# A change to a kernel

A Trainium2 kernel in raw Bass. Each change is traced through the code before it is run; then its result is given, and at the end why.

## The inputs

From the reference program:

~~~python
D_MODEL = 1024
BATCH = 1
SEQ = 1024
DEPTH = 2
DEC_BATCH = 8
DEC_SEQ = 4
PAST_LEN = 4096
PAGE_SIZE = 128
N_MIXERS = 2
HEAD_DIM = 64
A_HEADS = 12
A_KV_HEADS = 4
A_GROUP = A_HEADS // A_KV_HEADS
WINDOW = 128
BLOCK = 128
W_BUF = min(WINDOW, PAST_LEN)
B_WIDTH = 768
B_GROUPS = 4
B_GROUP_DIM = B_WIDTH // B_GROUPS
CHUNK = 128
X_HEADS = 4
X_WIDTH = X_HEADS * HEAD_DIM
N_MEM = 256
D_FF = 2816
CONV_W = 3
N_A = (DEPTH + 1) // 2
N_B = DEPTH // 2
A_Q = A_HEADS * HEAD_DIM
A_KV = A_KV_HEADS * HEAD_DIM
A_IN = A_Q + 2 * A_KV + X_WIDTH
A_OUT = A_Q + X_WIDTH
B_IN = 2 * B_WIDTH + X_WIDTH
B_OUT = B_WIDTH + X_WIDTH
EPS = 1e-6
NEG = -1e30
kernel_name = 'swa_sink_gmlp_chunk_memattn_convffn_step'
~~~

The reference program's inputs, by name, type and shape:

~~~text
x_prompt: float32 [1, 1024, 1024]
x_sample: float32 [8, 4, 1024]
cache_win_k: float32 [1, 8, 128, 4, 64]
cache_win_v: float32 [1, 8, 128, 4, 64]
cache_mem_k: float32 [2, 8, 256, 4, 64]
cache_mem_v: float32 [2, 8, 256, 4, 64]
state_conv: float32 [2, 8, 2, 2816]
mem_prompt: float32 [1, 256, 1024]
norm1_g: float32 [2, 1024]
norm2_g: float32 [2, 1024]
mem_norm_g: float32 [2, 1024]
w_in_a: float32 [1, 1024, 1536]
q_norm_a: float32 [1, 64]
k_norm_a: float32 [1, 64]
sinks_a: float32 [1, 12]
w_out_a: float32 [1, 1024, 1024]
w_in_b: float32 [1, 1024, 1792]
v_norm_b: float32 [1, 768]
w_s_b: float32 [1, 4, 128, 128]
b_s_b: float32 [1, 4, 128]
w_out_b: float32 [1, 1024, 1024]
w_mem_kv: float32 [2, 1024, 512]
xq_norm: float32 [2, 64]
xk_norm: float32 [2, 64]
w_ffn_in: float32 [2, 1024, 5632]
conv_w: float32 [2, 3, 2816]
conv_b: float32 [2, 2816]
w_down: float32 [2, 2816, 1024]
~~~

## The kernel

This version passes the check below. Parts that the changes do not touch are left out, as marked.

~~~python
from contextlib import ExitStack
import concourse.bass as bass
from concourse import mybir
F32 = mybir.dt.float32
F32R = mybir.dt.float32r
ACT = mybir.ActivationFunctionType
ALU = mybir.AluOpType
AX = mybir.AxisListType.X
P = 128
D_MODEL = 1024
KD = D_MODEL // P
SEQ = 1024
DEC_BATCH = 8
DEC_SEQ = 4
TS = DEC_BATCH * DEC_SEQ
T = TS + SEQ
NCH = 3
CH = T // NCH
BLOCK = 128
NB = SEQ // BLOCK
HD = 64
A_KV = 4
N_MEM = 256
# ... lines 24 to 27 left out
N_MEMU = 8
IN_A, IN_B, OUT_U = 12, 14, 8
FFN_UNITS = 3 * NF
R_INA = 0
# ... lines 32 to 36 left out
S_INA = N_MEMU
# ... lines 38 to 43 left out
SEL_ALL = 10
ALL_ROW = 20
NSEL = 11
N_SSQ = (KD - 1) * NCH
# ... lines 48 to 60 stand in the diff
    return s_i, q % NCH, 6 + q % 2, parts[q - 2] if q >= 2 else None, for_tiles
def spreads_at(slot):
# ... lines 63 to 72 left out
def item_pairs(layer):
    out = [("mem", p, 2 * b) for p in range(2) for b in range(NB // 2)]
    if layer == 0:
        out += [("swa", q, 2 * b) for q in range(6) for b in range(NB // 2)]
    return out
# ... lines 78 to 84 stand in the diff
ACT_STEPS = ({1: "window exp", 2: "memory exp", 3: "window turn", 4: "new turn", 5: "memory turn",
# ... lines 86 to 98 left out
def hybrid_step(nc, d, o, slopes):
    ctx = ExitStack()
    with ctx:
        cursor = [(nc.sbuf_base + 31) // 32 * 32]
        def size(shape):
            n = 4
            for s in shape[1:]:
                n *= s
            return (n + 31) // 32 * 32
        def put(name, shape, dt=F32):
            t = nc.alloc_sbuf_tensor_at(name, shape, dt, offset=cursor[0])
            cursor[0] += size(shape)
            return t
        def sem(name):
            return ctx.enter_context(nc.semaphore(name))
        x = put("x", [P, KD, T])
        raw = put("raw", [P, 2, D_MODEL])
        w_hi = put("w_hi", [P, 2, D_MODEL], F32R)
        w_lo = put("w_lo", [P, 2, D_MODEL], F32R)
        ident = put("ident", [P, P])
        sel = put("sel", [P, NSEL, 32])
        gain = put("gain", [P, 6, KD])
        hgain = put("hgain", [P, 6])
        qgain = put("qgain", [P, 3])
# ... lines 123 to 134 left out
        cursor[0] = state_at
        mem_root_t = put("mem_root_t", [32, N_MEM])
        cursor[0] = state_out_at
        mem_rstd = put("mem_rstd", [32, N_MEM])
        cursor[0] = state_end
# ... lines 140 to 144 left out
        r_at = cursor[0]
        cursor[0] = h_at
        s_k = put("s_k", [P, 2, DEC_BATCH, KEYS_S])
# ... lines 148 to 152 left out
        sp_pad = put("sp_pad", [P, 5, 256])
        assert cursor[0] <= r_at
        cursor[0] = r_at
        z = put("z", [P, IN_B, T])
        assert cursor[0] <= r_at + 50688 + 9216
# ... lines 158 to 165 stand in the diff
        z_sq = put("z_sq", [P, 2, T])
        hole_at = cursor[0]
# ... lines 168 to 195 stand in the diff
        cursor[0] = keep_at
# ... lines 197 to 202 left out
        cursor[0] = gate_at
        vn_tok = put("vn_tok", [P, 2, 768])
        mixed = put("mixed", [P, 2, 6 * P])
        cursor[0] = gate_at
# ... lines 207 to 209 left out
        cursor[0] = end_b
# ... lines 211 to 213 left out
        cursor[0] = r_at
# ... lines 215 to 222 left out
        top = nc.sbuf_usable_end // 32 * 32
        cursor[0] = top - (2 * size([P, T]) + size([P, 4, CH]) + 2 * size([P, CH]))
        assert cursor[0] >= mix_at, (cursor[0], mix_at)
        ssq = put("ssq", [P, T])
# ... lines 227 to 234 stand in the diff
        ps = ctx.enter_context(nc.psum_tensor("ps", [P, 8, 512], F32))
        def banks(b, n, width):
            return ps[:, b:b + n, :].rearrange("p b n -> p (b n)")[:, 0:width]
        consts = sem("consts_landed")
        consts2 = sem("sel_t_landed")
# ... lines 240 to 243 left out
        raw_landed = [sem(f"raw_landed{s}") for s in range(2)]
        hi_cut = sem("hi_cut")
        prepped = sem("units_prepared")
        proj = sem("chunks_projected")
        freed = [sem(f"chunks_taken{s}") for s in range(2)]
        squared = sem("squares_written")
        squared_x = sem("x_squares_written")
        ssq_added = sem("squares_added")
# ... lines 252 to 257 stand in the diff
        h_ready = sem("h_low_parts")
        outs = sem("outputs_written")
        state_stored = sem("conv_state_written")
        neg = sem("constants_derived")
        v_stored = sem("window_v_stored")
        n_out = [0]
        mem_sqd, mem_add, mem_st, mem_root, mem_rs, mem_bc = (sem(f"mem_{n}") for n in
            ("squared", "squares_added", "stat", "root", "rstd", "spread"))
        mem_hc, mem_hr = (sem(f"mem_h_{n}") for n in ("high", "ready"))
        mem_rbt, mem_stored = sem("mem_rstd_of_tokens_written"), sem("mem_v_stored")
        mem_kn, mem_vt = sem("mem_k_normed"), sem("mem_v_turned")
        mem_vd = sem("mem_v_taken")
        mem_ksq = sem("mem_k_squared")
        mem_proj, mem_taken = sem("mem_projected"), sem("mem_projections_taken")
        mx = []
# ... lines 273 to 294 left out
        @block.sync
# ... lines 296 to 302 stand in the diff
            load_front(0)
            load_x(0, slice(0, KD // 2), 0)
            sp.dma_start(gain[:, :, :], d["gain"]).then_inc(gain_landed, 16)
# ... lines 306 to 346 left out
        def _(pool):
# ... lines 348 to 392 left out
            for l in range(2):
# ... lines 394 to 398 left out
                def make_bias(ij):
                    i, j = ij // 3, ij % 3
                    for half in range(2):
                        pool.tensor_scalar(bias[:, ij % 2, half, :], nd_p[:, :], float(slopes[6 * i + 3 * half + j]),
                                           1.0, ALU.mult, ALU.mult).then_inc(m["bias_made"], 1)
# ... lines 404 to 411 left out
                def sample_step(step):
                    if step == "window norm":
# ... lines 414 to 417 left out
                        ins.then_inc(m["s_normed"], 1)
                    if step == "memory norm":
# ... lines 420 to 434 stand in the diff
                    sample_step(step_of(POOL_STEPS, l, it))
# ... lines 436 to 452 left out
        def _(pe):
# ... lines 454 to 463 left out
            def chunk(slot, ws, c, ks, landed):
                t0 = c * CH
                products(ps[:, 3 * slot + c, 0:CH],
# ... lines 467 to 473 stand in the diff
                    if early is not None:
                        early(c)
                    if cut is not None:
# ... lines 477 to 484 stand in the diff
                pe.wait_ge(ssq_added, N_SSQ * w)
# ... lines 486 to 505 left out
            def x_squares(ks):
                for k in ks:
# ... lines 508 to 514 stand in the diff
            def mem_unit(n, r, u):
                l, bank = r // 4, 3 * ((u + 1) % 2) + r % 2
# ... lines 517 to 544 left out
            def memory_step(u):
                if u == 2:
                    pe.wait_ge(mem_ksq, 4)
                    for t in range(4):
                        mm = pe.matmul(ps[0:32, 7, 0:N_MEM], sel[:, t, :], mk_sq[:, t, :], start=(t == 0),
                                       stop=(t == 3))
# ... lines 551 to 567 stand in the diff
                                              mv_t[:, 2 * l + t, kc * P:(kc + 1) * P], ident[:, :])
                    mm.then_inc(mem_vt, 1)
            def mixer_stats(l, m, idx, first, last):
                zs = z_sq if l == 0 else z_sq1
                if l == 1 and idx == 2:
                    pe.wait_ge(m["z_sq_added"], 5)
                else:
                    pe.wait_ge(m["z_sq"], idx + 1)
                for c in range(NCH):
# ... lines 577 to 582 stand in the diff
                    for par in range(2):
                        for c in range(4):
                            b = 2 * c + par
                            mm = pe.matmul(out[32 * c:32 * c + 32], stationary[:, 32 * b:32 * b + 32], moving(b),
# ... lines 587 to 592 stand in the diff
                    for j in range(3):
# ... lines 594 to 663 left out
            def prompt_attention(l):
# ... lines 665 to 668 left out
                def scores(n):
                    kind, q, b = item(l, n)
                    if n >= 2:
                        pe.wait_ge(m["ready"] if item(l, n - 2)[0] == "swa" else m["exped"], n - 1)
                    q0 = TS + b * BLOCK
                    for part in range(2):
                        for half in range(2):
                            rows, lanes = slice(64 * half, 64 * half + 64), slice(64 * part, 64 * part + 64)
                            out = ps[lanes, 2 * (n % 2) + half]
                            if kind == "swa":
                                w0, w1 = max(BLOCK if b == 0 else 0, 64 * part), 192 + 64 * part
                                keys = z[rows, 6 + q // 3, q0 - BLOCK + w0:q0 - BLOCK + w1]
                            else:
                                w0, w1 = 0, 256
                                keys = mem_k[rows, 2 * l + q, :]
                            tile = q if kind == "swa" else mem_tile(l, q)
                            mm = pe.matmul(out[:, w0:w1], z[rows, tile, q0 + 64 * part:q0 + 64 * part + 64], keys,
                                           start=True, stop=True)
                    mm.then_inc(m["scored"], 1)
# ... lines 688 to 693 stand in the diff
# ... lines 694 to 698 left out
                def values(n):
# ... lines 700 to 704 left out
                    for kc in range(kc0, 2):
                        for half in range(2):
# ... lines 707 to 713 left out
                            mm = pe.matmul(ps[64 * half:64 * half + 64, 6, o0:o0 + P], vals, pt[:, n % 2, at:at + P],
# ... lines 715 to 721 stand in the diff
                        turn(2 * (it - 2))
                        turn(2 * (it - 2) + 1)
                    if it < M:
                        scores(2 * it + 1)
# ... lines 726 to 731 stand in the diff
                tiles = [("s", 0)] + [("p", b) for b in range(NB)]
# ... lines 733 to 765 left out
            for l in range(2):
# ... lines 767 to 769 left out
                if l == 0:
                    front()
                    for n, (kind, q) in enumerate(FRONT):
                        if n >= 2 and kind == "in":
# ... lines 774 to 786 stand in the diff
                                mem_spread()
                else:
                    first_units(2 * l, s0, r0 // 2)
                    for u in range(2, nu):
                        def after(c):
                            for q in spreads_at(NCH * (u - (IN_B - 3)) + c):
                                s_i, cq, bank, need, _ = spread_b(q)
                                pe.wait_ge(m["z_rstd"], 1)
                                if need is not None:
                                    pe.wait_ge(m["z_normed"], need)
                                rows = slice(32 * cq, 32 * cq + 32)
                                pe.matmul(ps[:, bank, 0:CH], sel_t[rows, s_i, :], rstd[rows, :], start=True,
                                          stop=True).then_inc(m["z_spread"], 1)
                        unit(s0 + u, (r0 + u) // 2, u % 2, after=after if u >= IN_B - 3 else None)
                        if u in (2, 3):
# ... lines 802 to 841 stand in the diff
# ... lines 842 to 884 left out
        def _(act):
            def scopy(out, in_):
                return act.activation(out, in_, ACT.Copy)
# ... lines 888 to 942 left out
            for e in range(KD * NCH):
                if e in X_LANDS:
                    act.wait_ge(x_landed[X_LANDS.index(e)], 16)
# ... lines 946 to 948 left out
# ... lines 949 to 955 stand in the diff
# ... lines 956 to 977 left out
            def memory_step(u):
                if u == 2:
                    act.wait_ge(mem_st, 2)
                    act.activation(mem_root_t[:, :], ps[0:32, 7, 0:N_MEM], ACT.Sqrt, bias=cols[0:32, 0:1],
                                   scale=1.0 / HD).then_inc(mem_root, 1)
                if u in (5, 6):
# ... lines 984 to 990 stand in the diff
            def sample_step(l, step):
# ... lines 992 to 1028 left out
            def prompt_attention(l):
# ... lines 1030 to 1032 left out
                def exps(n):
                    kind, q, b = item(l, n)
                    act.wait_ge(m["ready"], n + 1)
                    if n >= RING:
                        act.wait_ge(m["pturned"], n - RING + 1)
                    w0 = BLOCK if kind == "swa" and b == 0 else 0
                    for half in range(2):
                        if kind == "swa":
                            dst, src, sign = se[:, n % RING, half, w0:257], s_raw[:, n % 2, half, w0:257], -1.0
                        else:
                            dst, src, sign = se[:, n % RING, half, 0:256], ps[:, 2 * (n % 2) + half, 0:256], 1.0
                        ins = act.activation(dst, src, ACT.Exp, bias=st[:, n % 4, 0, half:half + 1], scale=sign,
                                             accum_out=st[:, n % 4, 1, half:half + 1])
                    ins.then_inc(m["exped"], 1)
# ... lines 1047 to 1055 left out
                def cut(e):
                    c, k = e // KD, CUT_ORDER[l][e % KD]
                    if e == 0:
                        act.wait_ge(m["s_pv_taken"], 2 if l == 0 else 1)
                        if l == 1:
                            act.wait_ge(m["gate_mult"], NB + 1)
                    if k >= 6:
                        act.wait_ge(m["o_taken"], 4 * (k - 5))
                    elif l == 0:
# ... lines 1065 to 1077 stand in the diff
                            cut(e)
# ... lines 1079 to 1141 left out
            for l in range(2):
# ... lines 1143 to 1150 left out
                for n, (kind, u) in enumerate(FRONT if l == 0 else [("in", v) for v in range(IN_B)]):
# ... lines 1152 to 1173 left out
                    if t in tiles:
# ... lines 1175 to 1179 left out
                        if l == 1 and u >= 2:
                            slot = 0 if u == 2 else 1
                            act.wait_ge(m["z_stat"], min(u - 1, 2))
                            if u >= 4:
# ... lines 1184 to 1205 stand in the diff
                    act.dma_start(o["chunk_p"], z[:, 6:12, T - BLOCK:T]).then_inc(outs, 16)
                    act.dma_start(o["chunk_s"], z[:, 6:12, 0:TS]).then_inc(outs, 16)
# ... lines 1208 to 1258 left out
        def _(dve):
            TT, TSC, STT = dve.tensor_tensor, dve.tensor_scalar, dve.scalar_tensor_tensor
# ... lines 1261 to 1309 left out
            def memory_step(u):
                if u == 2:
                    dve.wait_ge(mem_root, 2)
                    dve.reciprocal(mem_rstd[:, :], mem_root_t[:, :]).then_inc(mem_rs, 1)
                if u in (3, 4):
                    dve.wait_ge(mem_bc, 2 * (u - 3) + 3)
                    for t in range(2 * (u - 3), 2 * (u - 3) + 2):
                        STT(out=mem_k[:, t, :], in0=mem_k[:, t, :], scalar=hgain[:, 4 + t // 2:5 + t // 2],
                            in1=ps[:, 7, (t % 2) * N_MEM:(t % 2 + 1) * N_MEM], op0=ALU.mult, op1=ALU.mult) \
                            .then_inc(mem_kn, 1)
            def fill(l, pad, tile):
                m = mx[l]
                qv = q_pad[:, pad].rearrange("p i (c u r) -> p i c u r", c=4, u=4)
                for i in range(2):
                    for half in range(2):
                        rows = slice(64 * half, 64 * half + 64)
                        at = (2 * i + half) * DEC_SEQ
                        ins = dve.tensor_copy(qv[rows, i, :, 0:4:3, at:at + DEC_SEQ],
                                              z[rows, tile(i), 0:TS].rearrange("p (c b t) -> p c b t", c=4, b=2))
                return ins
            def sample_step(l, step):
# ... lines 1331 to 1358 left out
                def outputs(tiles):
# ... lines 1360 to 1367 left out
                    ins.then_inc(m["s_pv_taken"], 1)
                if step == "first outputs":
                    dve.wait_ge(m["s_o_turned"], 1)
                    outputs(range(4))
# ... lines 1372 to 1394 stand in the diff
                    if n >= 4:
# ... lines 1396 to 1421 left out
                def scale(n):
                    dve.wait_ge(m["exped"], n + 1)
                    dve.reciprocal(st[:, n % 4, 2, :], st[:, n % 4, 1, :]).then_inc(m["recip"], 1)
                def out(p):
# ... lines 1426 to 1428 left out
                    dve.tensor_copy(z[:, q if kind == "swa" else mem_tile(l, q), t0:t0 + 2 * BLOCK],
                                    ps[:, 6, 0:2 * BLOCK]).then_inc(m["o_taken"], 1)
                def low(e):
                    c, k = e // KD, CUT_ORDER[l][e % KD]
                    cs = slice(c * CH, (c + 1) * CH)
# ... lines 1434 to 1440 stand in the diff
                        out(it - 3)
                    if it < M:
                        top(2 * it)
                    if 1 <= it <= M:
# ... lines 1445 to 1450 stand in the diff
                            low(e)
# ... lines 1452 to 1506 left out
                def scale(f, s):
                    dve.wait_ge(silued[l], f + 1)
                    dve.wait_ge(consts, 16 * NCONST)
                    TT(c_buf[:, s], c_buf[:, s], rb[:, :], ALU.mult).then_inc(c_scaled[l], 1)
# ... lines 1511 to 1560 left out
            for l in range(2):
                m = mx[l]
                tiles = stat_tiles(l)
# ... lines 1564 to 1569 stand in the diff
                        take_mem(u)
                        if n + 2 < len(FRONT):
                            low_front(n + 2)
                        if u == 3:
# ... lines 1574 to 1579 stand in the diff
                        cs = slice(c * CH, (c + 1) * CH)
                        TT(z[:, unit_tiles(l)[u], cs], ps[:, 3 * (u % 2) + c, 0:CH], rb[:, cs], ALU.mult) \
# ... lines 1582 to 1587 stand in the diff
                                dve.wait_ge(m["z_spread"], q + 1)
# ... lines 1589 to 1598 left out
                    if l == 1 and u == IN_B - 4:
                        dve.wait_ge(m["z_root"], 1)
                        dve.reciprocal(rstd[:, :], root[:, :]).then_inc(m["z_rstd"], 1)
                    if l == 0 and 1 <= n < len(FRONT) - 2:
# ... lines 1603 to 1623 stand in the diff
                    for q in range(NB + 1):
# ... lines 1625 to 1694 left out
    tiles = lambda v: v.reshape(-1, P).T
    twice = lambda v: np.concatenate([v, v])
    gain = np.stack([tiles(a[n][l]) for n in ("norm1_g", "norm2_g", "mem_norm_g") for l in range(2)], 1)
    hgain = np.stack([twice(v) for v in (a["q_norm_a"][0], a["k_norm_a"][0], a["xq_norm"][0], a["xq_norm"][1],
                                         a["xk_norm"][0], a["xk_norm"][1])], 1)
# ... lines 1700 to 1715 left out
    sel_t = np.tile(sel.transpose(2, 1, 0), (3, 1, 1))
# ... lines 1717 to 1725 left out
    ws = a["w_s_b"][0]
# ... lines 1727 to 1782 left out
~~~

## The check

Each version is built for the chip and then run in the instruction-level simulator with its race detector on. The run must end, and the outputs must be finite and agree with the reference within bounds. A version can fail by a data race, a semaphore race, a deadlock, NaN or inf, wrong values, a read of memory that it has not written, or a refusal by the build. The simulator fills memory that was never written with NaN and refuses most reads of bytes that still belong to an earlier tile.

## Change 1, to the kernel above

~~~diff
--- before.py
+++ after.py
@@ -48,13 +48,20 @@
 RING = 4
 KEYS_S = BLOCK + TS
 def unit_tiles(layer):
-    return list(range(IN_A)) if layer == 0 else [12, 13, *range(6, 12), *range(6)]
+    return [8, 9, *range(8), 10, 11] if layer == 0 else [12, 13, *range(6, 12), *range(6)]
 def stat_tiles(layer):
-    return list(range(10)) if layer == 0 else unit_tiles(1)[0:8]
+    return unit_tiles(layer)[0:10 if layer == 0 else 8]
 def sel_of(layer, t):
     return t if layer == 0 else SEL_ALL if t < 12 else t - 12
-def spreads_a():
-    return [(q // NCH, q % NCH, 1 + q % 5, q - 4 if q >= 5 else None) for q in range(30)]
+NORM_ORDER = [*range(24, 30), *range(24)]
+STAT_AT = {(2, 2): [0], (3, 0): [1], (3, 2): [2], (4, 1): [3], (5, 1): [4], (6, 1): [5], (7, 1): [6], (8, 1): [7],
+           (11, 0): [8, 9]}
+MEM_AT = {(6, 2): 2, (7, 0): 5, (7, 2): 3, (8, 0): 6, (8, 1): 4}
+SETS_AT = {9: [(0, 4), (1, 0), (1, 4), (2, 0), (2, 4), (3, 0)], 10: [(0, 4), (1, 0), (1, 4), (2, 0), (2, 4), (3, 0)],
+           11: [(2, 4), (3, 0)]}
+def set_at(u, c, k):
+    at = SETS_AT.get(u, [])
+    return 6 * (u - 9) + at.index((c, k)) if (c, k) in at else None
 def spread_b(q):
     parts = [6 * (i + 1) if i < NCH else 18 + i - NCH + 1 for i in range(9)]
     s_i, for_tiles = (SEL_ALL, list(range(6, 12))) if q < NCH else (q // NCH - 1, [11 + q // NCH])
@@ -78,7 +85,7 @@
 def item(layer, n):
     kind, q, b = item_pairs(layer)[n // 2]
     return kind, q, b + n % 2
-SAMPLE_AT = (4, 0)
+SAMPLE_AT = (5, 0)
 PE_STEPS = ({0: "window scores", 1: "memory scores", 3: "window turn", 4: "new turn", 5: "memory turn",
              6: "window values", 7: "memory values", 8: "first outputs", 9: "last outputs"},
             {0: "memory scores", 3: "memory turn", 4: "memory values", 5: "last outputs"})
@@ -158,8 +165,12 @@
         cursor[0] = r_at + size([P, IN_A, T])
         v_tok_at = cursor[0]
         v_tok = put("v_tok", [P, NB + 1, 256])
+        sel_at = cursor[0]
         sel_t = put("sel_t", [3 * 32, NSEL, P])
         keep_at = cursor[0]
+        cursor[0] = sel_at
+        sel_r = put("sel_r", [3 * 32, SEL_ALL, P], F32R)
+        cursor[0] = keep_at
         nd_p = put("nd_p", [P, 2 * BLOCK])
         nd_s = put("nd_s", [P, KEYS_S])
         mix_at = cursor[0]
@@ -168,28 +179,34 @@
         mv_t = put("mv_t", [P, 4, N_MEM])
         mem_rb = put("mem_rb", [P, N_MEM])
         hole_end = cursor[0]
+        cursor[0] = v_tok_at + size([P, NB + 1, 256]) - size([96, CH])
+        rstd_hi = put("rstd_hi", [96, CH], F32R)
+        assert cursor[0] <= sel_at
         cursor[0] = v_tok_at
         mem_x = put("mem_x", [P, KD, N_MEM])
         cursor[0] = r_at
-        x_sq = put("x_sq", [P, KD, T])
-        cursor[0] = r_at + 8 * size([P, T])
+        x_sq = [put("x_sq0", [P, KD // 2, T])]
         hm_hi = put("hm_hi", [P, KD, N_MEM], F32R)
         hm_lo = put("hm_lo", [P, KD, N_MEM], F32R)
+        assert cursor[0] <= r_at + 8 * size([P, T])
+        cursor[0] = r_at + 8 * size([P, T])
+        x_sq.append(put("x_sq1", [P, KD // 2, T]))
         assert cursor[0] <= r_at + IN_A * size([P, T])
-        cursor[0] = r_at + 6 * size([P, T])
+        cursor[0] = r_at + 10 * size([P, T])
         mem_sq = put("mem_sq", [P, 2, N_MEM])
         mem_ssq = put("mem_ssq", [P, N_MEM])
-        assert cursor[0] <= r_at + 7 * size([P, T])
-        cursor[0] = r_at + 7 * size([P, T])
+        assert cursor[0] <= r_at + 11 * size([P, T])
+        cursor[0] = r_at + 11 * size([P, T])
         mk_sq = put("mk_sq", [P, 4, N_MEM])
         cursor[0] = mix_at
         s_exp = put("s_exp", [P, RING, 2, 258])
         s_raw = put("s_raw", [P, 2, 2, 258])
         bias = put("bias", [P, 2, 2, 256])
-        stat = put("stat", [P, 4, 3, 2])
         k_tok = put("k_tok", [TS, 256])
         sp_new = put("sp_new", [TS, 3, P])
         s_stat = put("s_stat", [P, 6, 4])
+        stat_at = cursor[0]
+        stat = put("stat", [P, 4, 3, 2])
         end_a = cursor[0]
         cursor[0] = r_at + 10 * size([P, T])
         p_t = put("p_t", [P, 2, 2 * 2 * P])
@@ -227,8 +244,14 @@
         sq_ring = put("sq_ring", [P, 4, CH])
         assert hole_at >= mix_at + size([P, 2, T]) and hole_end <= cursor[0]
         root = put("root", [96, CH])
+        rstd_at = cursor[0]
         rstd = put("rstd", [96, CH])
+        after_rstd = cursor[0]
+        cursor[0] = rstd_at
+        rstd_lo = put("rstd_lo", [96, CH], F32R)
+        cursor[0] = after_rstd
         rb_at = cursor[0]
+        assert stat_at >= rb_at and hole_end <= rstd_at - size([96, CH])
         rb = put("rb", [P, T])
         assert mix_at + size([P, 2, T]) <= rb_at and gate_at + size([P, 2, T]) <= rb_at
         assert end_a <= top and end_b <= top, (end_a, end_b, top)
@@ -252,6 +275,7 @@
         ssq_sum = sem("square_sums")
         rooted = sem("roots_written")
         recip = sem("rstd_written")
+        sel_cut, z_hi = sem("sel_t_rounded"), sem("z_rstd_high_part")
         spread = sem("rstd_spread")
         rb_taken = sem("rstd_of_tokens_written")
         h_cut = sem("h_high_parts")
@@ -296,7 +320,7 @@
         def _(sp):
             def load_front(n):
                 kind, q = FRONT[n]
-                sp.dma_start(raw[:, n % 2], d["w"][S_INA + q if kind == "in" else q]).then_inc(raw_landed[n % 2], 16)
+                sp.dma_start(raw[:, n % 2], d["w"][S_INA + unit_tiles(0)[q] if kind == "in" else q]).then_inc(raw_landed[n % 2], 16)
             def load_x(j, ks, c):
                 cs = slice(c * CH, (c + 1) * CH)
                 sp.dma_start(x[:, ks, cs], d["x_t"][:, ks, cs]).then_inc(x_landed[j], 16)
@@ -420,15 +444,17 @@
                         pool.wait_ge(m["s_recip"], 3 if l == 0 else 1)
                         v = s_p[:, 3, :]
                         pool.tensor_scalar(v, v, ss[:, 5, 3:4], 1.0, ALU.mult, ALU.mult).then_inc(m["s_normed"], 1)
-                if l == 0:
-                    pool.wait_ge(m["z_normed"], 30)
-                    pool.wait_ge(mem_stored, 16)
-                    make_bias(0)
-                    make_bias(1)
-                pool.memset(sp_pad[:, :, :], 0.0).then_inc(m["ppad_zeroed"], 1)
+                if l == 1:
+                    pool.memset(sp_pad[:, :, :], 0.0).then_inc(m["ppad_zeroed"], 1)
                 for it, (kind, q, b) in enumerate(item_pairs(l)):
                     normalise(2 * it)
                     normalise(2 * it + 1)
+                    if l == 0 and it == 1:
+                        pool.wait_ge(m["z_normed"], 30)
+                        pool.wait_ge(mem_stored, 16)
+                        make_bias(0)
+                        make_bias(1)
+                        pool.memset(sp_pad[:, :, :], 0.0).then_inc(m["ppad_zeroed"], 1)
                     if kind == "swa" and b == 0 and 1 <= q < 5:
                         pool.wait_ge(m["ready"], 2 * it)
                         make_bias(q + 1)
@@ -467,7 +493,7 @@
                          lambda k: w_hi[:, ws, k * P:(k + 1) * P], lambda k: w_lo[:, ws, k * P:(k + 1) * P],
                          lambda k: h_hi[:, k, t0:t0 + CH], lambda k: h_lo[:, k, t0:t0 + CH], ks, landed=landed) \
                     .then_inc(proj, 1)
-            def unit(n, r, slot, w=None, early=None, after=None, cut=None, ws=None):
+            def unit(n, r, slot, w=None, early=None, after=None, cut=None, ws=None, inside=None):
                 pe.wait_ge(prepped, n + 1)
                 for c in range(NCH):
                     pe.wait_ge(freed[slot], 3 * r + c - 2)
@@ -477,8 +503,12 @@
                         chunk(slot, slot, c, CUT_ORDER[cut],
                               lambda k: pe.wait_ge(mx[cut]["o_done"], KD * c + CUT_ORDER[cut].index(k) + 1))
                     else:
-                        chunk(slot, slot if ws is None else ws, c, range(KD), None if w is None else
-                              (lambda k: pe.wait_ge(h_ready, KD * NCH * w + KD * c + k + 1)))
+                        landed = None
+                        if w is not None:
+                            landed = (lambda k: pe.wait_ge(h_ready, KD * NCH * w + KD * c + k + 1))
+                        if inside is not None:
+                            landed = (lambda k: inside(c, k))
+                        chunk(slot, slot if ws is None else ws, c, range(KD), landed)
                     if after is not None:
                         after(c)
             def norm_stat(w):
@@ -508,7 +538,7 @@
                     pe.wait_ge(squared_x, NCH * (k + 1))
                     for c in range(NCH):
                         mm = pe.matmul(ps[32 * c:32 * c + 32, 7, 0:CH], sel[:, SEL_ALL, :],
-                                       x_sq[:, k, c * CH:(c + 1) * CH], start=(k == 0), stop=(k == KD - 1),
+                                       x_sq[k // 4][:, k % 4, c * CH:(c + 1) * CH], start=(k == 0), stop=(k == KD - 1),
                                        skip_group_check=True)
                 if ks[-1] == KD - 1:
                     mm.then_inc(ssq_sum, 1)
@@ -551,17 +581,17 @@
                     mm.then_inc(mem_st, 1)
                 if u in (3, 4):
                     pe.wait_ge(mem_rs, 2)
-                    if u == 4:
-                        pe.wait_ge(mem_kn, 2)
+                    pe.wait_ge(sel_cut, 1)
+                    pe.wait_ge(mem_vd, u - 2)
                     for t in range(2 * (u - 3), 2 * (u - 3) + 2):
                         pe.matmul(ps[:, 7, (t % 2) * N_MEM:(t % 2 + 1) * N_MEM], sel_t[0:32, t, :], mem_rstd[:, :],
                                   start=True, stop=True).then_inc(mem_bc, 1)
                 if u in (5, 6):
                     l = u - 5
                     if u == 5:
-                        pe.wait_ge(mem_kn, 4)
+                        pe.wait_ge(mem_root, 2)
                     else:
-                        pe.wait_ge(mem_vd, 1)
+                        pe.wait_ge(mem_kn, 2)
                     for kc in range(2):
                         for t in range(2):
                             mm = pe.transpose(ps[:, 7, (kc * 2 + t) * P:(kc * 2 + t + 1) * P],
@@ -577,6 +607,23 @@
                     mm = pe.matmul(ps[32 * c:32 * c + 32, 6, 0:CH], sel[:, sel_of(l, stat_tiles(l)[idx]), :],
                                    zs[:, idx % 2, c * CH:(c + 1) * CH], start=first, stop=last, skip_group_check=True)
                 mm.then_inc(m["z_stat"], 1)
+            def z_set(j):
+                m = mx[0]
+                if j == 0:
+                    pe.wait_ge(sel_cut, 1)
+                    pe.wait_ge(mem_kn, 4)
+                    pe.wait_ge(m["z_rstd"], 1)
+                else:
+                    pe.wait_ge(m["z_normed"], 2 * j)
+                if j == 12:
+                    pe.wait_ge(m["z_rstd"], 2)
+                for part in (rstd_hi, rstd_lo):
+                    for i in range(2 * j, 2 * j + 2):
+                        t, c = NORM_ORDER[i] // NCH, NORM_ORDER[i] % NCH
+                        rows = slice(32 * c, 32 * c + 32)
+                        mm = pe.matmul(ps[:, 6 + i % 2, 0:CH], sel_r[rows, t, :], part[rows, :], start=part is rstd_hi,
+                                       stop=part is rstd_lo, skip_group_check=True)
+                mm.then_inc(m["z_spread"], 2)
             def sample_step(l, step):
                 m = mx[l]
                 def in_groups(out, stationary, moving, first, last, skip=False):
@@ -587,6 +634,7 @@
                                            start=first and par == 0, stop=last and par == 1, skip_group_check=skip)
                     return mm
                 if step == "window scores":
+                    pe.wait_ge(m["turned_taken"], 6)
                     pe.wait_ge(m["qpad_filled"], 1)
                     pe.wait_ge(m["caches"], 16 * 5)
                     pe.wait_ge(m["s_keys"], 1)
@@ -688,6 +736,8 @@
                 def turn(n):
                     kind, q, b = item(l, n)
                     pe.wait_ge(m["normed"], n + 1)
+                    if n == 0 and l == 0:
+                        pe.wait_ge(m["turned_taken"], 5)
                     if n >= 2:
                         pe.wait_ge(m["pturned_taken"], n - 1)
                     for kc in range(1 if kind == "swa" and b == 0 else 0, 2):
@@ -715,7 +765,30 @@
                                            start=(kc == kc0), stop=(kc == 1))
                     if n % 2 == 1:
                         mm.then_inc(m["pv"], 1)
-                for it in range(M + 2):
+                def turn_values(q):
+                    if q >= 2:
+                        pe.wait_ge(m["turned_taken"], q - 1)
+                    for b in ([2 * q, 2 * q + 1] if q < 4 else [8]):
+                        w, t0 = (BLOCK, TS + b * BLOCK) if b < 8 else (TS, 0)
+                        for t in range(2):
+                            at = ((b % 2) * 2 + t) * P
+                            mm = pe.transpose(ps[0:w, 4 + q % 2, at:at + P], z[:, 10 + t, t0:t0 + w], ident[:, :])
+                    mm.then_inc(m["turned"], 1)
+                if l == 0:
+                    pe.wait_ge(mem_vd, 2)
+                    pe.wait_ge(freed[0], 3 * ((R_INA + IN_A) // 2))
+                    pe.wait_ge(freed[1], 3 * ((R_INA + IN_A) // 2))
+                    scores(0)
+                    scores(1)
+                    z_set(14)
+                    turn_values(0)
+                    turn_values(1)
+                    scores(2)
+                    turn_values(2)
+                    turn_values(3)
+                    scores(3)
+                    turn_values(4)
+                for it in range(0 if l == 1 else 2, M + 2):
                     if it < M:
                         scores(2 * it)
                     if it >= 2:
@@ -726,6 +799,11 @@
                     if it >= 2:
                         values(2 * (it - 2))
                         values(2 * (it - 2) + 1)
+                    if l == 0 and it == 2:
+                        pe.wait_ge(m["z_normed"], 30)
+                        for t in range(2):
+                            mm = pe.transpose(ps[0:TS, 7, t * P:(t + 1) * P], z[:, 6 + t, 0:TS], ident[:, :])
+                        mm.then_inc(m["turned"], 1)
                     sample_step(l, step_of(PE_STEPS, l, it))
             def gate():
                 m = mx[1]
@@ -774,13 +852,21 @@
                             def after(c):
                                 if q == 2 and c == 1:
                                     mem_stat()
+                                for idx in STAT_AT.get((q, c), []):
+                                    if idx == 8:
+                                        pe.wait_ge(m["z_normed"], 24)
+                                    mixer_stats(l, m, idx, idx in (0, 8), idx in (7, 9))
+                                if (q, c) in MEM_AT:
+                                    memory_step(MEM_AT[q, c])
+                                if c == 2 and set_at(q, 3, 0) is not None:
+                                    z_set(set_at(q, 3, 0))
+                            def inside(c, k):
+                                if set_at(q, c, k) is not None:
+                                    z_set(set_at(q, c, k))
                             def early(c):
                                 if 3 <= q <= 6 and c < 2:
                                     pe.wait_ge(mem_taken, 2 * (q - 3) + c + 1)
-                            unit(n, q // 2, q % 2, early=early, after=after, ws=n % 2)
-                            if q - 2 < len(tiles):
-                                mixer_stats(l, m, q - 2, q - 2 == 0, q - 2 == len(tiles) - 1)
-                            memory_step(q - 4)
+                            unit(n, q // 2, q % 2, early=early, after=after, ws=n % 2, inside=inside)
                         elif n >= 2:
                             mem_unit(n, q, 2 + q // 2)
                             if q == 0:
@@ -802,40 +888,11 @@
                             mixer_stats(l, m, u - 2, u - 2 == 0, False)
                         if u == len(tiles) + 1:
                             mixer_stats(l, m, 2, False, True)
-                if l == 0:
-                    for q in range(5):
-                        if q == 0:
-                            pe.wait_ge(mem_vd, 2)
-                            pe.wait_ge(freed[0], 3 * ((R_INA + IN_A) // 2))
-                            pe.wait_ge(freed[1], 3 * ((R_INA + IN_A) // 2))
-                        if q >= 2:
-                            pe.wait_ge(m["turned_taken"], q - 1)
-                        bank = 7 if q % 2 == 0 else 0
-                        for b in ([2 * q, 2 * q + 1] if q < 4 else [8]):
-                            w, t0 = (BLOCK, TS + b * BLOCK) if b < 8 else (TS, 0)
-                            for t in range(2):
-                                at = ((b % 2) * 2 + t) * P
-                                mm = pe.transpose(ps[0:w, bank, at:at + P], z[:, 10 + t, t0:t0 + w], ident[:, :])
-                        mm.then_inc(m["turned"], 1)
-                if l == 0:
-                    pe.wait_ge(m["z_rstd"], 1)
-                    for s_i, c, bank, need in spreads_a():
-                        if need is not None:
-                            pe.wait_ge(m["z_normed"], need)
-                        pe.matmul(ps[:, bank, 0:CH], sel_t[32 * c:32 * c + 32, s_i, :], rstd[32 * c:32 * c + 32, :],
-                                  start=True, stop=True).then_inc(m["z_spread"], 1)
-                else:
+                if l == 1:
                     pe.wait_ge(freed[0], 3 * ((R_INB + IN_B) // 2))
                     pe.wait_ge(freed[1], 3 * ((R_INB + IN_B) // 2))
                     pe.wait_ge(m["z_normed"], 24)
                     gate()
-                if l == 0:
-                    pe.wait_ge(m["z_normed"], 30)
-                    pe.wait_ge(m["turned_taken"], 5)
-                    for t in range(2):
-                        mm = pe.transpose(ps[0:TS, 7, t * P:(t + 1) * P], z[:, 6 + t, 0:TS], ident[:, :])
-                    mm.then_inc(m["turned"], 1)
-                    pe.wait_ge(m["turned_taken"], 6)
                 if l == 1:
                     pe.wait_ge(m["gate_biased"], NB + 1)
                 prompt_attention(l)
@@ -949,7 +1006,7 @@
             for k in range(KD):
                 for c in range(NCH):
                     cs = slice(c * CH, (c + 1) * CH)
-                    act.activation(x_sq[:, k, cs], x[:, k, cs], ACT.Square).then_inc(squared_x, 1)
+                    act.activation(x_sq[k // 4][:, k % 4, cs], x[:, k, cs], ACT.Square).then_inc(squared_x, 1)
             high_of_mem(0)
             high_front(2)
             act.wait_ge(consts, 16 * NCONST)
@@ -984,7 +1041,7 @@
                     l = u - 5
                     act.wait_ge(mem_vt, l + 1)
                     scopy(mem_v[:, l, :, :], ps[:, 7, :].rearrange("p (k f) -> p k f", k=2)).then_inc(mem_vd, 1)
-                if u == 6:
+                if u == 7:
                     act.wait_ge(mem_kn, 4)
                     act.dma_start(o["mem_k"], mem_k[:, :, :]).then_inc(outs, 16)
                     n_out[0] += 1
@@ -1065,13 +1122,28 @@
                         act.wait_ge(m["o_taken"], 8 + 4 * (k + 1))
                     cs = slice(c * CH, (c + 1) * CH)
                     scopy(h_hi[:, k, cs], z[:, out_tile(l, k), cs]).then_inc(m["o_cut"], 1)
-                for it in range(M + 2):
+                def take_values(q):
+                    act.wait_ge(m["turned"], q + 1)
+                    if q < 4:
+                        scopy(v_tok[:, 2 * q:2 * q + 2, :].rearrange("p b n -> p (b n)"), ps[:, 4 + q % 2, :]) \
+                            .then_inc(m["turned_taken"], 1)
+                    else:
+                        scopy(v_tok[0:TS, NB, :], ps[0:TS, 4, 0:256]).then_inc(m["turned_taken"], 1)
+                if l == 0:
+                    for n in range(4):
+                        take_values(n)
+                        exps(n)
+                    take_values(4)
+                for it in range(0 if l == 1 else 2, M + 2):
                     if it >= 2:
                         take(2 * (it - 2))
                         take(2 * (it - 2) + 1)
                     if it < M:
                         exps(2 * it)
                         exps(2 * it + 1)
+                    if l == 0 and it == 2:
+                        act.wait_ge(m["turned"], 6)
+                        scopy(k_tok[:, :], ps[0:TS, 7, 0:256]).then_inc(m["turned_taken"], 1)
                     sample_step(l, step_of(ACT_STEPS, l, it))
                     if it >= M:
                         for e in range(4 * (it - M), min(4 * (it - M) + 4, 7)):
@@ -1184,22 +1256,18 @@
                                 act.wait_ge(m["z_sq_added"], u - 3)
                         act.activation(zs[:, slot, :], z[:, t, :], ACT.Square).then_inc(m["z_sq"], 1)
                     if l == 0:
-                        memory_step(u - 4)
-                    if u == len(tiles) + 1:
-                        act.wait_ge(m["z_stat"], len(tiles) if l == 0 else 3)
+                        if u == 5:
+                            act.wait_ge(consts2, 16)
+                            scopy(sel_r[:, :, :], sel_t[:, 0:SEL_ALL, :]).then_inc(sel_cut, 1)
+                        for step in {6: [2, 5], 7: [6], 9: [7]}.get(u, []):
+                            memory_step(step)
+                        if u == 10:
+                            act.wait_ge(m["z_rstd"], 1)
+                    if u in ((7, 10) if l == 0 else (9,)):
+                        act.wait_ge(m["z_stat"], 3 if l == 1 else 8 if u == 7 else 10)
                         act.activation(root[:, :], ps[0:96, 6, 0:CH], ACT.Sqrt, bias=cols[0:96, 0:1],
                                        scale=cols[0:96, 1 + l:2 + l]).then_inc(m["z_root"], 1)
                 if l == 0:
-                    for q in range(5):
-                        act.wait_ge(m["turned"], q + 1)
-                        bank = 7 if q % 2 == 0 else 0
-                        if q < 4:
-                            scopy(v_tok[:, 2 * q:2 * q + 2, :].rearrange("p b n -> p (b n)"), ps[:, bank, :]) \
-                                .then_inc(m["turned_taken"], 1)
-                        else:
-                            scopy(v_tok[0:TS, NB, :], ps[0:TS, bank, 0:256]).then_inc(m["turned_taken"], 1)
-                    act.wait_ge(m["turned"], 6)
-                    scopy(k_tok[:, :], ps[0:TS, 7, 0:256]).then_inc(m["turned_taken"], 1)
                     n_out[0] += 2 * DEC_BATCH + 1
                 else:
                     act.wait_ge(m["z_normed"], 24)
@@ -1372,23 +1440,41 @@
                 if step == "last outputs":
                     dve.wait_ge(m["s_o_turned"], 2 if l == 0 else 1)
                     outputs(range(4, 8) if l == 0 else range(6, 8))
+            def z_norm(j):
+                m = mx[0]
+                q = NORM_ORDER[2 * j]
+                g_c = qgain[:, 0:1] if q < 18 else hgain[:, 1:2] if q < 24 else qgain[:, 1:2]
+                dve.wait_ge(m["z_spread"], 2 * j + 2)
+                zz = z[:, :, :].rearrange("p t n -> p (t n)")[:, q * CH:(q + 2) * CH] \
+                    .rearrange("p (a n) -> p a n", a=2)
+                STT(out=zz, in0=zz, scalar=g_c, in1=ps[:, 6:8, 0:CH], op0=ALU.mult, op1=ALU.mult) \
+                    .then_inc(m["z_normed"], 2)
+            def z_rstd_parts(j):
+                m = mx[0]
+                dve.wait_ge(m["z_root"], j + 1)
+                dve.reciprocal(rstd[:, :], root[:, :]).then_inc(z_hi, 1)
+                dve.wait_ge(z_hi, 2 * j + 1)
+                dve.tensor_copy(rstd_hi[:, :], rstd[:, :]).then_inc(z_hi, 1)
+                dve.wait_ge(z_hi, 2 * j + 2)
+                TT(rstd_lo[:, :], rstd[:, :], rstd_hi[:, :].bitcast(F32), ALU.subtract).then_inc(m["z_rstd"], 1)
             def prompt_attention(l):
                 m = mx[l]
                 pairs = item_pairs(l)
                 st = stat if l == 0 else stat1
                 M = len(pairs)
-                if l == 0:
-                    for i in range(2):
-                        ins = dve.tensor_copy(s_k[:, i, :, BLOCK:KEYS_S],
-                                              z[:, 6 + i, 0:TS][:, None, :].to_broadcast([P, DEC_BATCH, TS]))
-                    ins.then_inc(m["s_keys"], 1)
-                    dve.wait_ge(m["qpad_zeroed"], 1)
-                    for j in range(3):
-                        ins = fill(0, j, lambda i: 3 * i + j)
-                    ins.then_inc(m["qpad_filled"], 1)
-                else:
+                if l == 1:
                     dve.wait_ge(m["qpad_zeroed"], 1)
                     fill(1, 0, lambda i: 12 + i).then_inc(m["qpad_filled"], 1)
+                def sample_queries(j):
+                    if j == 0:
+                        for i in range(2):
+                            ins = dve.tensor_copy(s_k[:, i, :, BLOCK:KEYS_S],
+                                                  z[:, 6 + i, 0:TS][:, None, :].to_broadcast([P, DEC_BATCH, TS]))
+                        ins.then_inc(m["s_keys"], 1)
+                        dve.wait_ge(m["qpad_zeroed"], 1)
+                    ins = fill(0, j, lambda i: 3 * i + j)
+                    if j == 2:
+                        ins.then_inc(m["qpad_filled"], 1)
                 def top(n):
                     kind, q, b = item(l, n)
                     s4 = n % 4
@@ -1434,7 +1520,16 @@
                     dve.wait_ge(m["o_cut"], e + 1)
                     TT(h_lo[:, k, cs], z[:, out_tile(l, k), cs], h_hi[:, k, cs].bitcast(F32), ALU.subtract) \
                         .then_inc(m["o_done"], 1)
-                for it in range(M + 3):
+                if l == 0:
+                    top(0)
+                    z_norm(14)
+                    top(1)
+                    scale(0)
+                    top(2)
+                    scale(1)
+                    top(3)
+                    dve.wait_ge(m["z_normed"], 30)
+                for it in range(0 if l == 1 else 2, M + 3):
                     if 1 <= it <= M:
                         scale(2 * it - 2)
                     if it >= 3:
@@ -1445,6 +1540,8 @@
                         scale(2 * it - 1)
                     if it < M:
                         top(2 * it + 1)
+                    if l == 0 and 2 <= it < 5:
+                        sample_queries(it - 2)
                     sample_step(l, step_of(DVE_STEPS, l, it))
                     if it >= M:
                         for e in range(4 * (it - M), min(4 * (it - M) + 4, 7)):
@@ -1564,6 +1661,7 @@
                 nu, r0 = (IN_A, R_INA) if l == 0 else (IN_B, R_INB)
                 if l == 0:
                     low_front(2)
+                    dve.wait_ge(neg, 4)
                 norm_rstd(2 * l)
                 for n, (kind, u) in enumerate(FRONT if l == 0 else [("in", v) for v in range(IN_B)]):
                     if kind == "mem":
@@ -1574,6 +1672,8 @@
                             low_of_mem(1)
                         continue
                     for c in range(NCH):
+                        if l == 0 and set_at(u, c, 4) is not None:
+                            z_norm(set_at(u, c, 4))
                         dve.wait_ge(proj, FRONT_X.index((u, c)) + 1 if l == 0 and u < 2 else 3 * (r0 + u) + c + 1)
                         if u == 0:
                             dve.wait_ge(rb_taken, NCH * 2 * l + c + 1)
@@ -1582,6 +1682,13 @@
                             .then_inc(freed[u % 2], 1)
                         if l == 0 and u == 2 and c == 1:
                             mem_rstd_of_tokens()
+                        if l == 0 and set_at(u, c + 1, 0) is not None:
+                            z_norm(set_at(u, c + 1, 0))
+                        if l == 0 and (u, c) == (8, 1):
+                            memory_step(4)
+                            z_rstd_parts(0)
+                        if l == 0 and (u, c) == (11, 0):
+                            z_rstd_parts(1)
                         if l == 1 and u >= IN_B - 3:
                             for q in spreads_at(NCH * (u - (IN_B - 3)) + c):
                                 _, cq, bank, _, for_tiles = spread_b(q)
@@ -1603,21 +1710,12 @@
                         low_front(n + 2)
                     if l == 0 and u == 1:
                         add_mem_squares()
-                    if l == 0:
+                    if l == 0 and u in (6, 7):
                         memory_step(u - 4)
                 if l == 0:
-                    dve.wait_ge(neg, 4)
                     dve.wait_ge(mem_stored, 16)
-                    dve.wait_ge(m["z_root"], 1)
-                    dve.reciprocal(rstd[:, :], root[:, :]).then_inc(m["z_rstd"], 1)
-                    for q in range(30):
-                        t, c = q // NCH, q % NCH
-                        g_c = qgain[:, 0:1] if t < 6 else hgain[:, 1:2] if t < 8 else qgain[:, 1:2]
-                        dve.wait_ge(m["z_spread"], q + 1)
-                        zz = z[:, t, c * CH:(c + 1) * CH]
-                        STT(out=zz, in0=zz, scalar=g_c, in1=ps[:, 1 + q % 5, 0:CH], op0=ALU.mult, op1=ALU.mult) \
-                            .then_inc(m["z_normed"], 1)
-                dve.wait_ge(m["z_normed"], 30 if l == 0 else 24)
+                if l == 1:
+                    dve.wait_ge(m["z_normed"], 24)
                 if l == 1:
                     dve.wait_ge(m["gate_in"], 16 * 4)
                     dve.wait_ge(m["gelud"], 12)
~~~

### Trace

1. Inventory, in diff order.
 - Layer 0 unit order becomes tiles 8,9,0..7,10,11, with tables for stats, memory steps and norm sets.
 - SAMPLE_AT is 5.
 - `sel_r` aliases `sel_t`, `rstd_hi` sits in the tail of `v_tok`, and `rstd_lo` aliases `rstd`.
 - `x_sq` is split, and hm, `mem_sq`, `mk_sq` and `stat` move.
 - `sel_cut` and `z_hi` are new semaphores.
 - SP loads weights by `unit_tiles`.
 - Pool normalises items 0..3 before the first biases.
 - PE gains `inside`, `z_set` and `turn_values`, and the memory steps get other waits.
 - ACT gains the rounding of sel, `take_values` and two roots.
 - DVE gains `z_norm`, `z_rstd_parts` and `sample_queries`, and `neg` is awaited earlier.

2. Space at `r_at`. A tile of T is 4224 bytes. `x_sq0` ends at 16896. `hm_hi` and `hm_lo` take 8192 each and end at 33280, below 33792. `x_sq1` fills tiles 8..11. `mem_sq` plus `mem_ssq` take 3072 in tile 10, and `mk_sq` takes 4096 in tile 11. They overlay x squares 6 and 7, the same k as before. All asserts that can be formed hold.

3. Does a projected tile overwrite live data? Units 0 and 1 write tiles 8 and 9 over x squares 4 and 5. Unit 6 writes tile 4 over `hm_hi`. The `early` waits end at `mem_taken` 8 for unit 6, chunk 1, so the memory units come before that chunk on PE. The FRONT list itself is left out. DVE writes tile 4 only after `proj` of unit 6, and the Trainium skill's TensorE page states that matmuls complete in program order, so the hm reads are over. Units 10 and 11 overwrite `mem_sq` and `mk_sq`; PE reads `mk_sq` at (6,2). Closed.

4. Statistics. Stat tiles are 8,9,0..5 for idx 0..7 and 6,7 for idx 8,9. Idx 7 runs at (8,1), reaching `z_stat` 8. ACT, in its unit 7 turn, takes root 1. Idx 8 and 9 run at (11,0) after `z_normed` 24, with `start=True` on idx 8. Rows of other tiles are then zero, so their root is that of the bias alone, which stays finite, and sel's zeros remove them. ACT writes root 2 after `z_rstd` 1, when the first reciprocal has read root. Sets 0..11 cover q 24..29 and 0..17, exactly tiles 8,9,0..5; sets 12..14 cover q 18..23, tiles 6 and 7. The gain limits 18 and 24 are even, so no pair straddles them.

5. Memory steps on bank 7. PE runs 2 at (6,2), 5 at (7,0), 3 at (7,2), 6 at (8,0), 4 at (8,1).
 - Step 5 waits `mem_root` 2, from ACT at unit 6.
 - Step 3 waits `mem_vd` 1 from ACT's step 5, and `mem_rs` 2 from DVE at the end of unit 6.
 - Step 6 waits `mem_kn` 2, from DVE's step 3 after unit 7.
 - Step 4 waits `mem_vd` 2, from ACT's step 6 in its unit 7 turn.
 ACT then waits `z_stat` 8. PE issues idx 7 at (8,1) before step 4, and its square precedes ACT's step 6. DVE runs step 4 and `z_rstd_parts(0)` after freeing (8,1). No cycle. Each bank 7 reader is awaited by the next writer.

6. `sel_r` writer. ACT at unit 5 waits `consts2` and copies `sel_t[:, 0:10]` onto the same addresses. PE waits `sel_cut` before the memory spread and before set 0. `SEL_ALL`, plane 10, is untouched. Selector constants should survive rounding, though their values are not printed in full.

7. High and low parts. The reciprocal increments `z_hi` to 1, the copy waits 1 and gives 2, and the subtraction waits 2. The second round waits 3 and 4, since its reciprocal is the third increment. The subtraction overwrites `rstd` in place, element for element. Can round 2 overwrite parts that PE still reads? Root 2 needs idx 8, behind `z_normed` 24, and DVE's `z_norm(11)` had waited `z_spread` 24. Closed.

8. Sets on banks 6 and 7. Set 0 at (9,0,k=4) waits `z_rstd` 1 and `mem_kn` 4, so the bank 6 root and bank 7 reads are over. Set 5 comes after (9,2); set 6 at (10,0,4) waits `z_normed` 12, and DVE calls `z_norm(5)` after freeing (9,2). Set 12 at (11,2,4) waits 24 and `z_rstd` 2; DVE computes those parts after (11,0). DVE's `z_norm(12)` stands before the `proj` wait of (11,2), which PE reaches only after issuing set 12. Set 13 follows chunk 2 and set 14 follows in attention. `z_normed` ends at 30.

9. Does `rstd_hi` collide with `v_tok`? It covers bytes 7808..9216. Blocks 6 and 7 are bytes 6144..8192, written by `take_values(3)` after `turned` 4. Set 14 precedes all value turns on PE, so its reads are complete. `mem_x`, 8192 bytes, also overlaps it, but its consumers feed the memory units that ended before root 1. Closed.

10. Attention opening. Item 0 is a memory item: tile 8, normed by `z_normed` 6, is read after set 13 waited 26. PE waits both `freed` counts before banks 0..5. Order by hand:
 - scores 0 and 1, set 14, turns of values 0 and 1, scores 2 (needs `exped` 1), turns 2 and 3, scores 3, turn 4.
 - ACT: values 0, exp 0, values 1, exp 1, and so on.
 - DVE: top 0, norm 14, top 1, scale 0, top 2.
 Exp 2 needs `ready` 3, which needs `exped` 1. Turn 4 needs `turned_taken` 3. It all drains.

11. Bank 6: `values(0)` at it=2 stands before PE's printed `z_normed` 30 wait. Can it meet DVE's read in `z_norm(14)`? `turn(0)` waits `turned_taken` 5, whose copy follows exp 3, which waits `ready` 4 from `top(3)`, queued on DVE after `z_norm(14)`. VectorE is strict FIFO, so this read is ordered first.

12. Early attention buffers. `s_exp` spans 8256 bytes from `mix_at`, inside `z_sq`'s 8448, whose last read ended with `z_stat` 10. `stat` lies inside `rb`, last read by DVE's own frees. `bias` is written only after `z_normed` 30 and `mem_stored`. `p_t` overlies tile 10, read by the value turns before `turn(0)`; its other DMA readers and the Q-pad zeroing waits are left out.

13. Sample part. `sample_queries` runs at it 2..4, giving `s_keys` and `qpad_filled`; PE wants them at it 5. K turns go to bank 7 at it 2 after `z_normed` 30, and ACT takes them as the sixth. The writes of `out(p)` touch prompt columns only, so they leave the sample queries intact.

14. Forecast. The riskiest new access is the bank 6 overwrite by `values(0)`, closed by the `turned_taken` 5 chain. What remains is unprinted: who increments `neg`, and the SP and Pool waits on moved tiles. The printed lines show no fault, so a pass is expected.

Verdict before the run: it passes the check (chance of passing: 75 in 100).

### Result

The version read memory that it had not written, or went out of bounds.

~~~text
RuntimeError: Attempt to read data for sbuf tensor sel_t_82 (id: 39) accessed memory that's potentially conflicting with
  - sel_r_83 (line 116, 
~~~

## Trying a fix

The message, cut after "line 116,", says that a read through `sel_t` met bytes now belonging to `sel_r`. Both start at `sel_at`. During unit 5 ACT's `scopy(sel_r[:, :, :], sel_t[:, 0:SEL_ALL, :])` rewrites planes 0 to 9 as `sel_r`. PE then waits `sel_cut` 1 in `memory_step(3)`, and its matmul still names `sel_t[0:32, t, :]` for planes 0 and 1; `memory_step(4)` does so for 2 and 3. The change's overlay and copy set this off; the wait itself guarantees the conflict. Layer 1's `spread_b` matmul has the same slip: `q // NCH - 1` gives planes 0 and 1. Only plane 10 still belongs to `sel_t`. Readers need the live tensor with float32 type, since `mem_rstd` and `rstd` are F32. A bitcast of `sel_r` supplies it without more space.

~~~diff
--- before.py
+++ after.py
@@ -585,5 +585,5 @@
                     pe.wait_ge(mem_vd, u - 2)
                     for t in range(2 * (u - 3), 2 * (u - 3) + 2):
-                        pe.matmul(ps[:, 7, (t % 2) * N_MEM:(t % 2 + 1) * N_MEM], sel_t[0:32, t, :], mem_rstd[:, :],
+                        pe.matmul(ps[:, 7, (t % 2) * N_MEM:(t % 2 + 1) * N_MEM], sel_r[0:32, t, :].bitcast(F32), mem_rstd[:, :],
                                   start=True, stop=True).then_inc(mem_bc, 1)
                 if u in (5, 6):
@@ -882,5 +882,6 @@
                                     pe.wait_ge(m["z_normed"], need)
                                 rows = slice(32 * cq, 32 * cq + 32)
-                                pe.matmul(ps[:, bank, 0:CH], sel_t[rows, s_i, :], rstd[rows, :], start=True,
+                                picked = sel_t[rows, s_i, :] if s_i == SEL_ALL else sel_r[rows, s_i, :].bitcast(F32)
+                                pe.matmul(ps[:, bank, 0:CH], picked, rstd[rows, :], start=True,
                                           stop=True).then_inc(m["z_spread"], 1)
                         unit(s0 + u, (r0 + u) // 2, u % 2, after=after if u >= IN_B - 3 else None)
~~~

After the copy, both printed spreads name the tensor that owns each plane, and `sel_cut` already orders the copy before them. Semaphore counts and space stay as they were. The values survive if the selectors are small constants such as 0 and 1, which is likely. The risks are a left-out reader of planes 0 to 9, a check that treats plane 10 as overlapped too, and a later fault in the new schedule that this stop hid. A pass is more likely than not. Chance of passing: 73 in 100.

The patched version passed the check.

The run confirms that both printed spreads may read through `sel_r`, and that the selector values and plane 10 hold in this check; neither hunk was run alone, nor the patched version on a chip. The same bytes reach PE in the same order, so the patch only quiets the ownership check. It gives up no overlap and no part of the change. A `sel_r` outside `sel_t` would also answer the refusal, at the cost of space; it was not run, and the printed lines do not show that it fits.

## Why change 1 failed

The rule comes from the message and the stated check: most reads through a tensor name are refused once a write under another name has taken those bytes, until the old name writes them again. Before the change `sel_r` did not exist, so planes 0 to 9 kept the name `sel_t` for both layers. The copy itself stands unchanged in the patched version, so it is not what was refused. A chip addresses bytes, so by the code only the checker objects; no chip run was made.

The trace in hindsight. Step 6 went wrong. It noted that ACT copies "onto the same addresses" and that PE waits `sel_cut` before the memory spread, then took ordering and surviving values as enough. It never set the name written against the name read. Step 5 scheduled memory steps 3 and 4 and looked only at bank 7 and the semaphores.

No step visited layer 1's unchanged `sel_t[rows, s_i, :]`. Step 6 remarked that plane 10 is untouched but did not evaluate `s_i` for q of 3 and above.

Step 14 called the bank 6 overwrite by `values(0)` the riskiest access and claimed that the printed lines show no fault. The printed alias, the copy and the two reads under the old name showed one. The closures of steps 8, 10 and 11 met no objection in the run of the patched version.

To carry over. When a change writes bytes of one tensor under a second tensor name, as with this constant rounded in place, list every read of the old name that follows before the old name writes those bytes again, including unchanged lines in later layers, and compare its bytes with those the new name took. A semaphore wait orders such a read but does not give the bytes back to the old name in this checker.
